# A change to a kernel

A Trainium2 kernel in raw Bass for eight cores. Each change is traced through the code before it is run; then its result is given, and at the end why.

## The inputs

From the reference program:

~~~python
D_MODEL = 1024
BATCH = 8
SEQ = 4096
DEPTH = 1
HEAD_DIM = 64
MIX_WIDTH = D_MODEL
ATTN_WIDTH = MIX_WIDTH // 2
SGU_WIDTH = MIX_WIDTH - ATTN_WIDTH
N_Q_HEADS = ATTN_WIDTH // HEAD_DIM
N_KV_HEADS = 2
Q_PER_KV = N_Q_HEADS // N_KV_HEADS
KV_WIDTH = N_KV_HEADS * HEAD_DIM
N_SGU_HEADS = 8
SGU_HEAD_DIM = SGU_WIDTH // N_SGU_HEADS
WINDOW = 128
BLOCK = 128
CHUNK = 128
NORM_EPS = 1e-5
NEG_INF = -1e30
SPLIT_SIZES = (ATTN_WIDTH, KV_WIDTH, KV_WIDTH, ATTN_WIDTH, SGU_WIDTH, SGU_WIDTH, SGU_WIDTH)
IN_WIDTH = sum(SPLIT_SIZES)
kernel_name = "hybrid_swa_sink_gmlp_parallel_heads"
def setup_inputs(seed: int = 0) -> dict:
    key = jax.random.key(seed)
    ks = jax.random.split(key, 12)
    f32 = jnp.float32
    x = jax.random.normal(ks[0], (BATCH, SEQ, D_MODEL), f32)
    norm_g = 1.0 + 0.02 * jax.random.normal(ks[1], (DEPTH, D_MODEL), f32)
    w_in = jax.random.normal(ks[2], (DEPTH, D_MODEL, IN_WIDTH), f32) * D_MODEL ** -0.5
    b_in = 0.02 * jax.random.normal(ks[3], (DEPTH, IN_WIDTH), f32)
    attn_sinks = 0.5 * jax.random.normal(ks[4], (DEPTH, N_Q_HEADS), f32)
    sgu_ln_g = 1.0 + 0.02 * jax.random.normal(ks[5], (DEPTH, SGU_WIDTH), f32)
    sgu_ln_b = 0.02 * jax.random.normal(ks[6], (DEPTH, SGU_WIDTH), f32)
    sgu_w = jax.random.normal(ks[7], (DEPTH, N_SGU_HEADS, CHUNK, CHUNK), f32) * CHUNK ** -0.5
    sgu_b = 1.0 + 0.02 * jax.random.normal(ks[8], (DEPTH, N_SGU_HEADS, CHUNK), f32)
    w_out = jax.random.normal(ks[9], (DEPTH, MIX_WIDTH, D_MODEL), f32) * MIX_WIDTH ** -0.5
    b_out = 0.02 * jax.random.normal(ks[10], (DEPTH, D_MODEL), f32)
    final_norm_g = 1.0 + 0.02 * jax.random.normal(ks[11], (D_MODEL,), f32)
    return {"x": x, "norm_g": norm_g, "w_in": w_in, "b_in": b_in,
            "attn_sinks": attn_sinks, "sgu_ln_g": sgu_ln_g, "sgu_ln_b": sgu_ln_b,
            "sgu_w": sgu_w, "sgu_b": sgu_b, "w_out": w_out, "b_out": b_out,
            "final_norm_g": final_norm_g}
~~~

## The kernel

This version passes the check below. Parts that the changes do not touch are left out, as marked.

~~~python
from contextlib import ExitStack
import itertools
import numpy as np
import ml_dtypes
import concourse.bass as bass
import concourse.mybir as mybir
from concourse.bass_utils import run_bass_kernel_spmd
F32 = mybir.dt.float32
BF16 = mybir.dt.bfloat16
AF = mybir.ActivationFunctionType
ALU = mybir.AluOpType
D = 1024
T = 4096
NCORES = 8
NT = T // 128
NS = T // 512
EPS = 1e-5
NCB = 22
CB_U, CB_VS, CB_ZS, CB_ZA, CB_Q, CB_K, CB_V = 0, 4, 8, 12, 16, 20, 21
PA_G, PA_BIAS, PA_ID, PA_W = 0, 8, 30, 94
PB_SINK, PB_LNB, PB_LNG, PB_BV, PB_MK, PB_MC, PB_W = 0, 4, 8, 12, 140, 332, 396
BLK_X, BLK_Y, BLK_Z = (0, 3), (1, 4), (2, 5)
S_BANK, V_BANK = 0, 4
POOL_W = ()
X1_BEHIND = (15, 16, 17, 18)
STIR = (24, 4)
LAST_PARTS = (512, 384, 128)
def build_program():
    nc = bass.Bass("TRN2", target_bir_lowering=False)
    def din(name, shape, dt=F32):
        return nc.dram_tensor(name, list(shape), dt, kind="ExternalInput").ap()
# ... lines 32 to 41 left out
    out_d = nc.dram_tensor("out", [T, D], F32, kind="ExternalOutput").ap()
    wout_v = wout_d.rearrange("(k p) c -> k p c", p=128)
    def x_rows(n):
        return x_d[n * 128:(n + 1) * 128, :]
    def out_rows(n):
        return out_d[n * 128:(n + 1) * 128, :]
    with ExitStack() as es:
        def sb(name, shape, dt):
            return es.enter_context(nc.sbuf_tensor(name, list(shape), dt))
        def sem(name):
            return es.enter_context(nc.semaphore(name))
# ... lines 53 to 66 left out
        PT = sb("PT", [128, 2, 1536], BF16)
        ET = sb("ET", [128, 2, 1536], BF16)
        LR = sb("LR", [128, 2, 512], F32)
# ... lines 70 to 75 left out
        WT = sb("WT_bf", [128, 8, 128], BF16)
# ... lines 77 to 94 left out
        pp = es.enter_context(nc.psum_tensor("pp", [128, 8, 512], F32))
# ... lines 96 to 116 left out
        d_mx = [sem(f"d_mx{i}") for i in range(4)]
        d_xt = [sem(f"d_xt{i}") for i in range(4)]
        d_wo = [sem(f"d_wo{i}") for i in range(8)]
        d_pa, d_pb, d_bvs, d_wT, d_bsB, d_bout, d_gf = (sem(n) for n in ("d_pa", "d_pb", "d_bvs", "d_wT", "d_bsB", "d_bout", "d_gf"))
        d_o = [sem(f"d_o{i}") for i in range(4)]
        d_end, d_end0, d_end1 = [sem(f"d_end{i}") for i in range(2, 6)], sem("d_end0"), sem("d_end1")
        at, used = {}, [0] * 8
        def bank(b):
            return pp[:, b, :]
        def stage(cb):
            i = cb % 8
            return xe[:, i, :] if i < 4 else mix32[:, (i - 4) * D:(i - 3) * D]
        def landed(cb):
            i = cb % 8
            return (d_xe[i] if i < 4 else d_mx[i - 4]), 16 * (cb // 8 + 1)
        def converted(cb):
            if cb in POOL_W:
                return s_wp, POOL_W.index(cb) + 1
            return s_wd, cb + 1 - sum(p < cb for p in POOL_W)
        def wide(st, tt):
            return xT[:, st % 2, :, tt * 128:(tt + 1) * 128]
        def kslot(n):
            return (n // 4 % 3) * 4 + n % 4
        def rsx_of(st, tt):
            return 4 * st + tt + 1 if st < 2 else 7 + st
        def blk(i):
            return slice(i * 256, (i + 1) * 256)
        def tensor(e):
            issued = {"scores": 0, "products": 0}
            def banks_free(banks):
                for b in banks:
                    if used[b]:
                        e.wait_ge(done[b], used[b])
            def take(name, b):
                used[b] += 1
                at[name] = (b, used[b])
                if used[b] > 1:
                    e.wait_ge(done[b], used[b] - 1)
                if b < V_BANK and issued["scores"]:
                    e.wait_ge(s_et, issued["scores"])
                if V_BANK <= b < V_BANK + 2 and issued["products"]:
                    e.wait_ge(s_ma, issued["products"])
            def stir(count):
                for _ in range(count):
                    e.matmul(bank(0), lhsT=zsT[:, 0, 0:128], rhs=zsT[:, 0, :], start=True, stop=True)
            def transposes(st, tt, b):
                take(("T", st, tt), b)
                e.wait_ge(s_xnd, 4 * st + tt + 1)
                out = bank(b).bitcast(BF16).rearrange("p (c t) -> p c t", c=8)
                for c in range(8):
                    i = e.transpose(out[:, c, :], xn[:, tt % 3, c * 128:(c + 1) * 128], ident)
                i.then_inc(full[b], 1)
            def need_w(cb):
                s, v = converted(cb)
                e.wait_ge(s, v)
            def need_xT(st, tt):
                if st < 2:
                    b, k = at["T", st, tt]
                    e.wait_ge(done[b], k)
                else:
                    e.wait_ge(d_xt[tt], 16 * (st - 1))
            def fm(name, st, cb, b):
                take((name, st), b)
                for k in range(8):
                    i = e.matmul(bank(b), lhsT=w_all[:, cb, k, :], rhs=xT[:, st % 2, k, :], start=(k == 0), stop=(k == 7))
                i.then_inc(full[b], 1)
            def by_tile(c, b, first, last):
                if first == 0:
                    take((f"u{c}", 0), b)
                    need_w(CB_U + c)
                for tt in range(first, last):
                    if c == 0:
                        need_xT(0, tt)
                    for k in range(8):
                        i = e.matmul(bank(b)[:, tt * 128:(tt + 1) * 128], lhsT=w_all[:, CB_U + c, k, :],
                                     rhs=xT[:, 0, k, tt * 128:(tt + 1) * 128], start=(k == 0), stop=(k == 7))
                if last == 4:
                    i.then_inc(full[b], 1)
            def vs_by_block():
                for tt in range(4):
                    take((f"vs{tt}", 0), 4 + tt)
                for c in range(4):
                    need_w(CB_VS + c)
                    for tt in range(4):
                        for k in range(8):
                            i = e.matmul(bank(4 + tt)[:, c * 128:(c + 1) * 128], lhsT=xT[:, 0, k, tt * 128:(tt + 1) * 128],
                                         rhs=w_all[:, CB_VS + c, k, :], start=(k == 0 and c == 0), stop=(k == 7),
                                         skip_group_check=True)
                        if c == 3:
                            i.then_inc(full[4 + tt], 1)
            def vs(st, tt, b):
                take((f"vs{tt}", st), b)
                for k in range(8):
                    i = e.matmul(bank(b), lhsT=wide(st, tt)[:, k, :], rhs=w_all[:, CB_VS:CB_VS + 4, k, :], start=(k == 0), stop=(k == 7))
                i.then_inc(full[b], 1)
            def values(st, b):
                take(("v", st), b)
                for tt in range(4):
                    for k in range(8):
                        i = e.matmul(bank(b)[:, tt * 128:(tt + 1) * 128], lhsT=wide(st, tt)[:, k, :], rhs=w_all[:, CB_V, k, :],
                                     start=(k == 0 and tt == 0), stop=(k == 7), skip_group_check=True)
                i.then_inc(full[b], 1)
            def scores(n):
                st, j = n // 4, n % 4
                if n:
                    e.wait_ge(s_et, n)
                banks_free(range(S_BANK, S_BANK + 4))
                issued["scores"] += 1
                if j == 0:
                    for name in ("q0", "q1", "q2", "q3", "k"):
                        b, k = at[name, st]
                        e.wait_ge(done[b], k)
                cur, prev = kslot(n), kslot(n - 1) if n else kslot(n)
                def quarter(i, g, slot, qh, keys, part):
                    r, q0 = slice(g * 64, (g + 1) * 64), j * 128 + qh * 64
                    return e.matmul(pp[part * 64:(part + 1) * 64, S_BANK + i // 3 * 2 + i % 3 // 2, i % 3 % 2 * 256:(i % 3 % 2 + 1) * 256],
                                    lhsT=kT[r, slot, keys * 64:(keys + 1) * 64], rhs=qT[r, st % 2, :, q0:q0 + 64],
                                    start=True, stop=True, skip_group_check=True)
                def kind_z(g):
                    quarter(BLK_Z[g], g, cur, 0, 0, 0)
                    return quarter(BLK_Z[g], g, prev, 1, 1, 1)
                def kind_x(g):
                    quarter(BLK_X[g], g, cur, 1, 0, 0)
                    return quarter(BLK_X[g], g, cur, 1, 1, 1)
                def kind_y(g):
                    quarter(BLK_Y[g], g, prev, 0, 0, 0)
                    return quarter(BLK_Y[g], g, prev, 0, 1, 1)
                kind_x(0), kind_x(1)
                kind_y(0), kind_y(1)
                kind_z(0)
                kind_z(1).then_inc(s_sc, 1)
            def products(n):
                p2, cur, prev = n % 2, kslot(n), kslot(n - 1)
                banks_free((V_BANK, V_BANK + 1))
                issued["products"] += 1
                if n == 0:
                    e.wait_ge(s_mk, 1)
                else:
                    e.wait_ge(s_fd, 2 * n)
                    e.wait_ge(s_ma, n)
                if n % 4 == 0:
                    b, k = at["v", n // 4]
                    e.wait_ge(done[b], k)
                def half(qh, what, g):
                    return pp[g * 64:(g + 1) * 64, V_BANK + qh, what * 256:(what + 1) * 256]
                def weights(what, slot, r, g):
                    return ones64[r, :] if what else v_r[r, slot, g * 64:(g + 1) * 64]
                for what in range(1 if n else 2):
                    for kh, slot in ((0, cur), (1, prev)) if n else ((0, cur),):
                        r = slice(kh * 64, (kh + 1) * 64)
                        for g in range(2):
                            e.matmul(half(kh, what, g), lhsT=weights(what, slot, r, g), rhs=PT[r, p2, blk(BLK_Z[g])], start=what == 0,
                                     stop=False, skip_group_check=True)
                for what in range(2):
                    for qh, where, slot in ((1, BLK_X, cur), (0, BLK_Y, prev)) if n else ((1, BLK_X, cur),):
                        for g in range(2):
                            i = e.matmul(half(qh, what, g), lhsT=weights(what, slot, slice(0, 128), g),
                                         rhs=(ET if what and n else PT)[:, p2, blk(where[g])],
                                         start=n == 0 and what == 0, stop=True, skip_group_check=True)
                i.then_inc(s_pv, 1)
            def mix(st, jj, b):
                take((f"mix{jj}", st), b)
                if jj == 0:
                    e.wait_ge(s_vl, 4 * st + 4)
                for pc in range(4):
                    for hh in range(2):
                        i = e.matmul(bank(b)[hh * 64:(hh + 1) * 64, pc * 128:(pc + 1) * 128], lhsT=vln[:, pc, (2 * jj + hh) * 64:(2 * jj + hh + 1) * 64],
                                     rhs=WT[:, 2 * jj + hh, :], start=(pc == 0), stop=True, skip_group_check=True)
                i.then_inc(full[b], 1)
            def cmat(b):
                take("cmat", b)
                e.wait_ge(s_WT, 1)
                for jj in range(4):
                    for hh in range(2):
                        i = e.matmul(bank(b)[hh * 64:(hh + 1) * 64, jj * 128:(jj + 1) * 128], lhsT=ones64[:, :], rhs=WT[:, 2 * jj + hh, :],
                                     start=(jj == 0), stop=True, skip_group_check=True)
                i.then_inc(full[b], 1)
            def out(n, hf, b, c0, width):
# ... lines 295 to 303 left out
                i.then_inc(full[b], 1)
            def half_out(n, hf, b):
                out(n, hf, b, 512 * hf, 512)
            e.wait_ge(s_zero, 1)
# ... lines 308 to 321 left out
            for c in range(4):
                need_w(CB_ZS + c)
                fm(f"zs{c}", 0, CB_ZS + c, c)
            for c in range(4):
                need_w(CB_ZA + c)
                fm(f"za{c}", 0, CB_ZA + c, 4 + c)
            need_w(CB_Q)
            fm("q0", 0, CB_Q, 0)
            transposes(1, 0, 6)
            need_w(CB_Q + 1)
            fm("q1", 0, CB_Q + 1, 1)
            transposes(1, 1, 7)
            need_xT(1, 0)
            vs(1, 0, 6)
            need_w(CB_Q + 2)
            fm("q2", 0, CB_Q + 2, 2)
            need_w(CB_Q + 3)
            fm("q3", 0, CB_Q + 3, 3)
            transposes(1, 2, 7)
            need_xT(1, 1)
            vs(1, 1, 6)
            need_w(CB_K)
            fm("k", 0, CB_K, 4)
            transposes(1, 3, 7)
            need_w(CB_V)
            values(0, 5)
            cmat(4)
            scores(0)
            need_xT(1, 2)
            vs(1, 2, 7)
            scores(1)
            need_xT(1, 3)
            fm("q0", 1, CB_Q, 6)
            products(0)
            fm("q1", 1, CB_Q + 1, 7)
            fm("q2", 1, CB_Q + 2, 6)
            scores(2)
            fm("q3", 1, CB_Q + 3, 7)
            products(1)
            mix(0, 0, 6)
            fm("k", 1, CB_K, 7)
            scores(3)
            mix(0, 1, 6)
            values(1, 7)
            products(2)
            mix(0, 2, 6)
            fm("u0", 1, CB_U, 0)
            fm("u1", 1, CB_U + 1, 1)
            mix(0, 3, 6)
            fm("u2", 1, CB_U + 2, 2)
            products(3)
            vs(1, 3, 3)
            fm("u3", 1, CB_U + 3, 7)
            fm("zs0", 1, CB_ZS, 6)
            fm("zs1", 1, CB_ZS + 1, 0)
            fm("zs2", 1, CB_ZS + 2, 1)
            fm("zs3", 1, CB_ZS + 3, 2)
            fm("za0", 1, CB_ZA, 3)
            fm("za1", 1, CB_ZA + 1, 4)
            fm("za2", 1, CB_ZA + 2, 5)
            fm("za3", 1, CB_ZA + 3, 7)
            scores(4)
            for st in range(1, NS - 1):
                n, o, x1 = 4 * st, 4 * (st - 1), st + 1
                for tt in range(4):
                    need_xT(x1, tt)
                fm("q0", x1, CB_Q, 6)
                if st == 1:
                    fm("q1", x1, CB_Q + 1, 7)
                scores(n + 1)
                if st == 1:
                    fm("q2", x1, CB_Q + 2, 6)
                products(n)
                mix(st, 0, 7)
                if st > 1:
                    fm("q1", x1, CB_Q + 1, 6)
                    fm("q2", x1, CB_Q + 2, 0)
                if st == 1:
                    for k in range(8):
                        e.wait_ge(d_wo[k], 16)
                if st == 1:
                    fm("q3", x1, CB_Q + 3, 0)
                half_out(o, 0, 1)
                half_out(o, 1, 6)
                scores(n + 2)
                products(n + 1)
                mix(st, 1, 7)
                if st > 1:
                    fm("q3", x1, CB_Q + 3, 6)
                fm("k", x1, CB_K, 0 if st > 1 else 6)
                half_out(o + 1, 0, 1)
                half_out(o + 1, 1, 6)
                scores(n + 3)
                products(n + 2)
                mix(st, 2, 7)
                values(x1, 6)
                half_out(o + 2, 0, 0)
                half_out(o + 2, 1, 1)
                half_out(o + 3, 0, 6)
                scores(n + 4)
                products(n + 3)
                mix(st, 3, 7)
                half_out(o + 3, 1, 6)
                fm("u0", x1, CB_U, 0)
                fm("u1", x1, CB_U + 1, 1)
                vs(x1, 0, 7)
                fm("u2", x1, CB_U + 2, 2)
                vs(x1, 1, 3)
                fm("u3", x1, CB_U + 3, 6)
                vs(x1, 2, 4)
                vs(x1, 3, 5)
                fm("zs0", x1, CB_ZS, 7)
                fm("zs1", x1, CB_ZS + 1, 0)
                fm("zs2", x1, CB_ZS + 2, 1)
                fm("zs3", x1, CB_ZS + 3, 2)
                fm("za0", x1, CB_ZA, 3)
                fm("za1", x1, CB_ZA + 1, 4)
                fm("za2", x1, CB_ZA + 2, 0)
                fm("za3", x1, CB_ZA + 3, 7)
            st, o = NS - 1, 4 * (NS - 2)
            n = 4 * st
            half_out(o, 0, 6)
            scores(n + 1)
            products(n)
            mix(st, 0, 7)
            half_out(o, 1, 6)
            half_out(o + 1, 0, 0)
            mix(st, 1, 7)
            half_out(o + 1, 1, 6)
            scores(n + 2)
            products(n + 1)
            mix(st, 2, 7)
            half_out(o + 2, 0, 6)
            half_out(o + 2, 1, 0)
            half_out(o + 3, 0, 6)
            mix(st, 3, 7)
            scores(n + 3)
            products(n + 2)
            half_out(o + 3, 1, 7)
            half_out(n, 0, 0)
            half_out(n, 1, 6)
            half_out(n + 1, 0, 7)
            products(n + 3)
            half_out(n + 1, 1, 1)
            half_out(n + 2, 0, 2)
            half_out(n + 2, 1, 3)
            out(n + 3, 0, 0, 0, 512)
            out(n + 3, 1, 7, 512, 384)
            out(n + 3, 2, 6, 896, 128)
        def scalar(e):
            warmed = itertools.count(1)
            def warm(func):
                c = next(warmed)
                e.activation(out=dmy[:, c:c + 1], in_=dmy[:, 0:1], func=func)
            squared = {"x": 0, "o": 0, "last": None}
            def into_junk(which):
                if squared["last"]:
                    e.wait_ge(s_sqx if squared["last"] == "x" else s_sqo, squared[squared["last"]])
                squared[which] += 1
                squared["last"] = which
            def square_x(st, tt):
                e.wait_ge(d_xa[tt], 16 * (st + 1))
                into_junk("x")
                e.activation(out=junk[:], in_=xa[:, tt, :], func=AF.Square, accum_out=st_ss[:, st % 2, tt:tt + 1]).then_inc(s_sqx, 1)
            def copy_T(st, tt):
                b, k = at["T", st, tt]
                e.wait_ge(full[b], k)
                e.activation(out=wide(st, tt), in_=bank(b).bitcast(BF16).rearrange("p (c t) -> p c t", c=8), func=AF.Copy).then_inc(done[b], 1)
            def fm(name, st, cb, dst, func):
                b, k = at[name, st]
                e.wait_ge(full[b], k)
                e.activation(out=dst, in_=bank(b), func=func, bias=bias_fm[:, cb:cb + 1]).then_inc(done[b], 1)
            def q(st, c):
                fm(f"q{c}", st, CB_Q + c, qT[:, st % 2, c, :], AF.Identity)
            def k(st):
                ks = (st % 3) * 4
                fm("k", st, CB_K, kT[:, ks:ks + 4, :].rearrange("p a b -> p (a b)"), AF.Identity)
            def gelu_u(st, c):
                if st:
                    e.wait_ge(s_ms, 4 * (st - 1) + c + 1)
                fm(f"u{c}", st, CB_U + c, uT[:, c, :], AF.Gelu)
            def gelu_vs(st, tt):
                b, k = at[f"vs{tt}", st]
                e.wait_ge(done[b], k)
                vb = tt
                e.activation(out=vs_f[:, vb, :], in_=vs_f[:, vb, :], func=AF.Gelu).then_inc(s_gv, 1)
            def silu_zs(st, c):
                if st:
                    e.wait_ge(s_uz, 4 * (st - 1) + c + 1)
                fm(f"zs{c}", st, CB_ZS + c, zsT[:, c, :], AF.Silu)
            def silu_za(st, c):
                if st and c == 0:
                    e.wait_ge(s_za, 4 * st)
                fm(f"za{c}", st, CB_ZA + c, zaT[:, c, :], AF.Silu)
            def exp_s(n):
                e.wait_ge(s_sc, n + 1)
                if n > 1:
                    e.wait_ge(s_pv, n - 1)
                e.activation(out=ET[:, n % 2, :].rearrange("p (g b) -> p g b", g=2),
                             in_=pp[:, S_BANK:S_BANK + 4, :].rearrange("p (g a) b -> p g (a b)", g=2)[:, :, 0:768], func=AF.Exp,
                             scale=0.125).then_inc(s_et, 1)
# ... lines 523 to 545 left out
            square_x(0, 3)
            copy_T(0, 2)
            copy_T(0, 3)
            for c in range(4):
                gelu_u(0, c)
# ... lines 551 to 560 left out
            silu_za(0, 1)
            square_x(1, 1)
            silu_za(0, 2)
            silu_za(0, 3)
            q(0, 0)
            copy_T(1, 0)
            square_x(1, 2)
            warm(AF.Exp)
            q(0, 1)
            copy_T(1, 1)
            square_x(1, 3)
            e.wait_ge(d_pb, 16)
            e.activation(out=esink[:], in_=sinks, func=AF.Exp).then_inc(s_es, 1)
            q(0, 2)
            q(0, 3)
            copy_T(1, 2)
            k(0)
            copy_T(1, 3)
            e.wait_ge(s_es, 1)
            exp_s(0)
            exp_s(1)
            q(1, 0)
            inverse(0)
            q(1, 1)
            q(1, 2)
            exp_s(2)
            q(1, 3)
            inverse(1)
            k(1)
            exp_s(3)
            square_x(2, 0)
            square_x(2, 1)
            inverse(2)
# ... lines 594 to 615 left out
            silu_za(1, 3)
            for st in range(1, NS - 1):
                n, o, x1 = 4 * st, 4 * (st - 1), st + 1
                more = st + 3 < NS
                warm(AF.Exp)
                if st == 1:
# ... lines 622 to 627 left out
                if st > 1:
                    q(x1, 1)
                    q(x1, 2)
                else:
                    q(x1, 3)
                    square_x(3, 2)
# ... lines 634 to 700 left out
        LAST = NT - 1
# ... lines 702 to 728 left out
            e.wait_ge(s_gfm, 1)
            e.wait_ge(s_root, 8)
            e.activation(out=last_x, in_=last_x, func=AF.Copy, scale=st_fr[:, 3:4]).then_inc(s_yl, 1)
            e.wait_ge(s_yl, 1)
            e.dma_start(out=out_rows(LAST)[:, 0:512], in_=last_x).then_inc(d_end0, 16)
        def vector(e):
            def convert(cb):
                s, v = landed(cb)
                e.wait_ge(s, v)
                e.tensor_tensor(out=w_all[:, cb, :, :], in0=stage(cb).rearrange("p (k c) -> p k c", k=8),
                                in1=gcol.unsqueeze(2).to_broadcast([128, 8, 128]), op=ALU.mult).then_inc(s_wd, 1)
            def scale_x(st, tt):
                e.wait_ge(s_rsx, rsx_of(st, tt))
                if st or tt == 3:
                    ot, ow = (st, 0) if tt == 3 else (st - 1, tt or 3)
                    if ot > 1:
                        e.wait_ge(d_xt[ow], 16 * (ot - 1))
                    else:
                        b, k = at["T", ot, ow]
                        e.wait_ge(full[b], k)
                e.tensor_scalar(out=xn[:, tt % 3, :], in0=xa[:, tt, :], scalar1=st_rs[:, st % 2, tt:tt + 1], scalar2=None,
                                op0=ALU.mult).then_inc(s_xnd, 1)
            def copy_T(st, tt):
                b, k = at["T", st, tt]
                e.wait_ge(full[b], k)
                e.tensor_copy(out=wide(st, tt), in_=bank(b).bitcast(BF16).rearrange("p (c t) -> p c t", c=8)).then_inc(done[b], 1)
            def q(st, c):
                b, k = at[f"q{c}", st]
                e.wait_ge(full[b], k)
                e.tensor_scalar(out=qT[:, st % 2, c, :], in0=bank(b), scalar1=bias_fm[:, CB_Q + c:CB_Q + c + 1], scalar2=None,
                                op0=ALU.add).then_inc(done[b], 1)
            def v(st):
                b, k = at["v", st]
                ks = (st % 3) * 4
                e.wait_ge(full[b], k)
                e.tensor_tensor(out=v_r[:, ks:ks + 4, :], in0=bank(b).rearrange("p (a c) -> p a c", a=4),
                                in1=bv_bc.unsqueeze(1).to_broadcast([128, 4, 128]), op=ALU.add).then_inc(done[b], 1)
            def vs_bias(st, tt):
                b, k = at[f"vs{tt}", st]
                e.wait_ge(full[b], k)
                if st:
                    e.wait_ge(s_vl, 4 * st + tt - 3)
                e.tensor_tensor(out=vs_f[:, tt, :], in0=bank(b), in1=bvs[:], op=ALU.add).then_inc(done[b], 1)
            def vs_stats(st, tt):
                t = 4 * st + tt
                e.wait_ge(s_gv, t + 1)
                e.bn_stats(out=st_bn[:, t % 4, :], in_=vs_f[:, t % 4, :]).then_inc(s_bn, 1)
            def vs_aggr(st, tt):
                t = 4 * st + tt
                e.wait_ge(s_bn, t + 1)
                e.bn_aggr(out=st_mv[:, t % 4, :], in_=st_bn[:, t % 4, :]).then_inc(s_mv, 1)
            def vs_norm(st, tt):
                t = 4 * st + tt
                if st and tt == 0:
                    b, k = at["mix3", st - 1]
                    e.wait_ge(full[b], k)
                e.wait_ge(s_lr, t + 1)
                e.tensor_scalar(out=vln[:, tt, :], in0=vs_f[:, t % 4, :], scalar1=st_mv[:, t % 4, 0:1], scalar2=st_lr[:, t % 4:t % 4 + 1],
                                op0=ALU.subtract, op1=ALU.mult).then_inc(s_vl, 1)
            def gate(st, c):
# ... lines 789 to 792 left out
                e.tensor_tensor(out=uT[:, c, :], in0=uT[:, c, :], in1=zsT[:, c, :], op=ALU.mult).then_inc(s_uz, 1)
            def mixed(st, jj):
                b, k = at[f"mix{jj}", st]
                t = 4 * st + jj
                e.wait_ge(full[b], k)
                if t > 1:
                    e.wait_ge(s_ms, t - 1)
                e.scalar_tensor_tensor(out=sgt[:, jj % 2, :].rearrange("p (c t) -> p c t", c=4), in0=bank(b).rearrange("p (c t) -> p c t", c=4),
                                       scalar=lng[:, jj:jj + 1], in1=Cmat[:, jj, :].unsqueeze(1).to_broadcast([128, 4, 128]),
                                       op0=ALU.mult, op1=ALU.add).then_inc(done[b], 1)
            def mask(n):
                e.wait_ge(s_et, n + 1)
                if n > 1:
                    e.wait_ge(s_pv, n - 1)
                to, of = (t[:, n % 2, :].rearrange("p (i c q) -> p i c q", i=6, c=4) for t in (PT, ET))
                m = mask6.rearrange("p (i q) -> p i q", i=6).unsqueeze(2).to_broadcast([128, 6, 4, 64])
                e.tensor_tensor(out=to, in0=of, in1=m, op=ALU.mult).then_inc(s_mk, 1)
            def fold(n):
                e.wait_ge(s_mk, n + 1)
                for rows, where in ((slice(64, 128), BLK_X), (slice(0, 64), BLK_Y)):
                    to, z = (t[rows, n % 2, :].rearrange("p (i q) -> p i q", i=6) for t in (ET, PT))
                    pick, rest = (slice(w[0], w[1] + 1, w[1] - w[0]) for w in (where, BLK_Z))
                    e.tensor_tensor(out=to[:, pick], in0=z[:, pick], in1=z[:, rest], op=ALU.add).then_inc(s_fd, 1)
            def gated(n):
                st, j, lb = n // 4, n % 4, n % 2
                e.wait_ge(s_za, n + 1)
                if st > 1 and j == 0:
                    b, k = at["o1", 4 * (st - 2) + 3]
                    e.wait_ge(full[b], k)
                e.tensor_tensor(out=mixT[:, st % 2, 0:4, j * 128:(j + 1) * 128].rearrange("p c (h q) -> p h c q", h=2),
                                in0=pp[:, V_BANK:V_BANK + 2, 0:256].rearrange("p h (c q) -> p h c q", c=4),
                                in1=LR[:, lb, :].rearrange("p (c h q) -> p h c q", c=4, h=2), op=ALU.mult).then_inc(s_ma, 1)
            def residual(n, hf, buf, c0, width):
                b, k = at[f"o{hf}", n]
                if hf == 0 and n < NT - 4:
                    e.wait_ge(s_bo, n + 1)
                elif hf == 0:
                    e.wait_ge(s_bl, n - NT + 5)
                e.wait_ge(full[b], k)
                e.tensor_tensor(out=buf[:, n % 4, c0:c0 + width], in0=bank(b)[:, 0:width], in1=buf[:, n % 4, c0:c0 + width],
                                op=ALU.add).then_inc(done[b], 1)
            def halves(n, hf):
                residual(n, hf, xe if n < NT - 4 else xa, 512 * hf, 512)
            def with_bias(n):
                if n < NT - 4:
                    e.wait_ge(d_xe[n % 4], 48 + 16 * (n // 4 + 1))
                    if n == 0:
                        e.wait_ge(d_bout, 16)
                    e.tensor_tensor(out=xe[:, n % 4, :], in0=xe[:, n % 4, :], in1=bout[:], op=ALU.add).then_inc(s_bo, 1)
                else:
                    e.wait_ge(s_xnd, n + 1)
                    e.tensor_tensor(out=xa[:, n % 4, :], in0=xa[:, n % 4, :], in1=bout[:], op=ALU.add).then_inc(s_bl, 1)
            def normed(n):
                if n == 0:
                    e.wait_ge(d_gf, 16)
                e.wait_ge(s_fr, n + 1)
                e.scalar_tensor_tensor(out=xe[:, n % 4, :], in0=xe[:, n % 4, :], scalar=st_fr[:, n % 4:n % 4 + 1], in1=gf[:],
                                       op0=ALU.mult, op1=ALU.mult).then_inc(s_y, 1)
            def normed_last(n, c0=0, width=D):
                s = n % 4
                e.wait_ge(s_root, 2 * s + 2)
                c = slice(c0, c0 + width)
                e.scalar_tensor_tensor(out=xa[:, s, c], in0=xa[:, s, c], scalar=st_fr[:, s:s + 1], in1=gf[:, c],
                                       op0=ALU.mult, op1=ALU.mult).then_inc(s_yd, 1)
            def gates(n):
                if n == 0:
                    for c in range(4):
                        b, k = at[f"za{c}", 0]
                        e.wait_ge(done[b], k)
                e.wait_ge(s_er, n + 1)
                e.tensor_tensor(out=LR[:, n % 2, :].rearrange("p (c q) -> p c q", c=4), in0=LR[:, n % 2, :].rearrange("p (c q) -> p c q", c=4),
                                in1=zaT[:, :, n * 128:(n + 1) * 128], op=ALU.mult).then_inc(s_za, 1)
            def WT_bf():
                e.wait_ge(d_wT, 16)
                e.wait_ge(d_pb, 16)
                e.tensor_tensor(out=WT[:], in0=stage_wT, in1=mask_c.unsqueeze(1).to_broadcast([128, 8, 128]), op=ALU.mult).then_inc(s_WT, 1)
            def Cmat_of():
                b, k = at["cmat"]
                e.wait_ge(d_bsB, 16)
                e.wait_ge(full[b], k)
                for jj in range(4):
                    i = e.scalar_tensor_tensor(out=Cmat[:, jj, :], in0=bank(b)[:, jj * 128:(jj + 1) * 128], scalar=lnb[:, jj:jj + 1],
                                               in1=Cmat[:, jj, :], op0=ALU.mult, op1=ALU.add)
                i.then_inc(done[b], 1)
            e.memset(zsT[:, 0, :], 0.0).then_inc(s_zero, 1)
            e.wait_ge(d_pa, 16)
            scale_x(0, 0)
            copy_T(0, 0)
            scale_x(0, 1)
            copy_T(0, 1)
            scale_x(0, 2)
            convert(0)
            scale_x(0, 3)
            for cb in range(1, 11):
                convert(cb)
            e.wait_ge(d_bvs, 16)
            vs_bias(0, 0)
            convert(11)
            vs_bias(0, 1)
            vs_bias(0, 2)
            convert(12)
            vs_bias(0, 3)
            convert(13)
            vs_stats(0, 0)
            vs_aggr(0, 0)
            convert(14)
            vs_stats(0, 1)
            vs_aggr(0, 1)
            convert(15)
            vs_stats(0, 2)
            vs_aggr(0, 2)
            convert(16)
            scale_x(1, 0)
            convert(17)
            vs_stats(0, 3)
            vs_aggr(0, 3)
            scale_x(1, 1)
            convert(18)
            vs_norm(0, 0)
            convert(19)
            scale_x(1, 2)
            vs_bias(1, 0)
            convert(20)
            scale_x(1, 3)
            vs_norm(0, 1)
            convert(21)
            vs_bias(1, 1)
            WT_bf()
            v(0)
            Cmat_of()
            vs_norm(0, 2)
            vs_norm(0, 3)
            mask(0)
            vs_bias(1, 2)
            mask(1)
            fold(1)
            for c in range(4):
                gate(0, c)
            gates(0)
            gated(0)
            mask(2)
            fold(2)
            mixed(0, 0)
            gates(1)
            gated(1)
            mixed(0, 1)
            mask(3)
            fold(3)
            v(1)
            mixed(0, 2)
            gates(2)
            gated(2)
            with_bias(0)
            with_bias(1)
            mixed(0, 3)
            scale_x(2, 0)
            gates(3)
            gated(3)
            vs_bias(1, 3)
            scale_x(2, 1)
            scale_x(2, 2)
# ... lines 954 to 970 left out
            with_bias(2)
            for st in range(1, NS - 1):
                n, o, x1 = 4 * st, 4 * (st - 1), st + 1
                def early(tt):
# ... lines 975 to 1001 left out
                else:
                    early(2)
                    gated(n + 1)
                    halves(o + 1, 0)
                    halves(o + 1, 1)
                    early(3)
                mask(n + 3)
                fold(n + 3)
                mixed(st, 2)
                v(x1)
                gated(n + 2)
                halves(o + 2, 0)
                halves(o + 2, 1)
                if st == 1:
                    early(0)
                halves(o + 3, 0)
                normed(o)
                mask(n + 4)
                fold(n + 4)
                mixed(st, 3)
                halves(o + 3, 1)
                if st == 1:
                    early(1)
                normed(o + 1)
                if st == 1:
                    early(2)
                gated(n + 3)
                vs_bias(x1, 0)
                if st == 1:
                    early(3)
                normed(o + 2)
                vs_stats(x1, 0)
                vs_aggr(x1, 0)
                vs_bias(x1, 1)
                normed(o + 3)
                vs_norm(x1, 0)
                vs_stats(x1, 1)
                vs_aggr(x1, 1)
                vs_bias(x1, 2)
                vs_norm(x1, 1)
                vs_stats(x1, 2)
                vs_aggr(x1, 2)
                vs_bias(x1, 3)
                vs_norm(x1, 2)
                vs_stats(x1, 3)
                vs_aggr(x1, 3)
                with_bias(n)
                vs_norm(x1, 3)
                gate(x1, 0)
                gate(x1, 1)
                with_bias(n + 1)
                gate(x1, 2)
                with_bias(n + 2)
                gate(x1, 3)
                if st + 2 < NS:
                    q(st + 2, 0)
                with_bias(n + 3)
            st, o = NS - 1, 4 * (NS - 2)
            n = 4 * st
            halves(o, 0)
            mask(n + 1)
            fold(n + 1)
            mixed(st, 0)
            halves(o, 1)
            gated(n)
            halves(o + 1, 0)
            mixed(st, 1)
            halves(o + 1, 1)
            normed(o)
            mask(n + 2)
            halves(o + 2, 0)
            mixed(st, 2)
            gated(n + 1)
            halves(o + 2, 1)
            fold(n + 2)
            halves(o + 3, 0)
            mixed(st, 3)
            mask(n + 3)
            halves(o + 3, 1)
            fold(n + 3)
            gated(n + 2)
            halves(n, 0)
            normed(o + 1)
            halves(n, 1)
            normed(o + 2)
            halves(n + 1, 0)
            halves(n + 1, 1)
            gated(n + 3)
            normed(o + 3)
            normed_last(n)
            halves(n + 2, 0)
            halves(n + 2, 1)
            normed_last(n + 1)
            residual(n + 3, 0, xa, 0, 512)
            residual(n + 3, 1, xa, 512, 384)
            par = LAST % 2
            b, k = at["o2", LAST]
            width = LAST_PARTS[2]
            e.wait_ge(full[b], k)
            e.wait_ge(s_ms, NT)
            e.tensor_tensor(out=last_y, in0=bank(b)[:, 0:width], in1=xa[:, 3, D - width:], op=ALU.add).then_inc(s_lasty, 1)
            e.tensor_tensor(out=bank(b)[:, 0:width], in0=bank(b)[:, 0:width], in1=xa[:, 3, D - width:], op=ALU.add).then_inc(s_lasty, 1)
            e.wait_ge(s_lasty, 2)
            e.scalar_tensor_tensor(out=bank(b)[:, width:2 * width], in0=bank(b)[:, 0:width], scalar=1.0 / D, in1=last_y, op0=ALU.mult,
                                   op1=ALU.mult, accum_out=st_ms[:, par, 2:3]).then_inc(s_lasty, 1)
            normed_last(n + 2, 0, 512)
# ... lines 1108 to 1118 left out
        def gpsimd(e):
# ... lines 1120 to 1126 left out
            def rstd_vs(st, tt):
                t = 4 * st + tt
                v = t % 4
                e.wait_ge(s_mv, t + 1)
                e.tensor_scalar(out=st_ve[:, v:v + 1], in0=st_mv[:, v, 1:2], scalar1=1.0, scalar2=EPS, op0=ALU.mult,
                                op1=ALU.add).then_inc(s_ve, 1)
                e.wait_ge(s_ve, t + 1)
                e.tensor_tensor(out=st_lr[:, v:v + 1], in0=st_ve[:, v:v + 1], in1=nh[:, 0:1], op=ALU.pow).then_inc(s_lr, 1)
            def rstd_o(n):
                s = n % 4
                e.wait_ge(s_sqo, n + 1)
                e.tensor_scalar(out=st_fm[:, s:s + 1], in0=st_fs[:, s:s + 1], scalar1=1.0 / D, scalar2=EPS, op0=ALU.mult,
                                op1=ALU.add).then_inc(s_fm, 1)
                e.wait_ge(s_fm, n + 1)
                e.tensor_tensor(out=st_fr[:, s:s + 1], in0=st_fm[:, s:s + 1], in1=nh[:, 0:1], op=ALU.pow).then_inc(s_fr, 1)
            def sgu(st, jj):
                b, k = at[f"mix{jj}", st]
                if st > 1 and jj == 0:
                    ob, ok = at["o1", 4 * (st - 2) + 3]
                    e.wait_ge(full[ob], ok)
                e.wait_ge(s_uz, 4 * st + jj + 1)
                e.wait_ge(done[b], k)
                e.tensor_tensor(out=mixT[:, st % 2, 4 + jj, :], in0=sgt[:, jj % 2, :], in1=uT[:, jj, :], op=ALU.mult).then_inc(s_ms, 1)
            def gates(n):
                st, j, lb = n // 4, n % 4, n % 2
                if j == 0:
                    for c in range(4):
                        b, k = at[f"za{c}", st]
                        e.wait_ge(done[b], k)
                e.wait_ge(s_er, n + 1)
                e.tensor_tensor(out=LR[:, lb, :].rearrange("p (c q) -> p c q", c=4), in0=LR[:, lb, :].rearrange("p (c q) -> p c q", c=4),
                                in1=zaT[:, :, j * 128:(j + 1) * 128], op=ALU.mult).then_inc(s_za, 1)
            def load_w_out(k):
                e.dma_start(out=w_out[:, k, :], in_=wout_v[k]).then_inc(d_wo[k], 16)
# ... lines 1161 to 1179 left out
            for k in range(8):
                load_w_out(k)
            sgu(0, 0)
            sgu(0, 1)
            rstd_x(2, 0, 4)
            sgu(0, 2)
            sgu(0, 3)
            rstd_vs(1, 0)
            rstd_vs(1, 1)
            rstd_vs(1, 2)
            rstd_vs(1, 3)
            for st in range(1, NS - 1):
                n, o, x1 = 4 * st, 4 * (st - 1), st + 1
                if st > 1 and st + 2 < NS:
                    rstd_x(st + 2, 0, 4)
                gates(n)
                sgu(st, 0)
                gates(n + 1)
                if st == 1:
                    rstd_x(st + 2, 0, 4)
                sgu(st, 1)
                rstd_o(o)
                gates(n + 2)
                sgu(st, 2)
                rstd_o(o + 1)
                gates(n + 3)
                sgu(st, 3)
                rstd_o(o + 2)
                rstd_o(o + 3)
                rstd_vs(x1, 0)
                rstd_vs(x1, 1)
                rstd_vs(x1, 2)
                rstd_vs(x1, 3)
            st, o = NS - 1, 4 * (NS - 2)
            n = 4 * st
            gates(n)
            sgu(st, 0)
            rstd_o(o)
            sgu(st, 1)
            gates(n + 1)
            sgu(st, 2)
            rstd_o(o + 1)
            sgu(st, 3)
            rstd_o(o + 2)
            gates(n + 2)
            rstd_o(o + 3)
            gates(n + 3)
            e.wait_ge(s_sqo, NT - 1)
            e.tensor_scalar(out=st_fm[:, 2:3], in0=st_ms[:, LAST % 2, 3:4], scalar1=1.0 / D, scalar2=EPS, op0=ALU.mult,
                            op1=ALU.add).then_inc(s_fm, 1)
            b, k = at["o0", LAST]
            e.wait_ge(done[b], k)
            e.wait_ge(s_ms, NT)
            e.tensor_tensor(out=last_x, in0=xa[:, 3, 0:512], in1=gf[:, 0:512], op=ALU.mult).then_inc(s_gfm, 1)
        def sync(e):
            def load_x(st, tt):
                if st:
                    e.wait_ge(s_xnd, 4 * (st - 1) + tt + 1)
                e.dma_start(out=xa[:, tt, :], in_=x_rows(4 * st + tt)).then_inc(d_xa[tt], 16)
            def load_w(cb):
                if cb >= 8:
                    s, v = converted(cb - 8)
                    e.wait_ge(s, v)
                e.dma_start(out=stage(cb), in_=win_d[cb]).then_inc(landed(cb)[0], 16)
            def load_xe(n):
                s = n % 4
                if n < 4:
                    c, v = converted(16 + s)
                    e.wait_ge(c, v)
                else:
                    e.wait_ge(d_o[s], 16 * (n // 4))
                e.dma_start(out=xe[:, s, :], in_=x_rows(n)).then_inc(d_xe[s], 16)
            def turn(st, tt):
                if tt == 0:
                    b, k = at["v" if st == 2 else "za3", st - 2]
                    e.wait_ge(full[b], k)
                e.wait_ge(s_xnd, 4 * st + tt + 1)
                e.dma_start_transpose(out=wide(st, tt), in_=xn[:, tt % 3, :]).then_inc(d_xt[tt], 16)
            def store(n):
                e.wait_ge(s_y, n + 1)
                e.dma_start(out=out_rows(n), in_=xe[:, n % 4, :]).then_inc(d_o[n % 4], 16)
            for tt in range(4):
                load_x(0, tt)
            for cb in range(NCB):
                load_w(cb)
                if cb == 2:
                    e.dma_start(out=bvs[:], in_=bvs_d).then_inc(d_bvs, 16)
                if cb in X1_BEHIND:
                    load_x(1, X1_BEHIND.index(cb))
                if cb == 19:
                    e.dma_start(out=pb[:], in_=pb_d).then_inc(d_pb, 16)
            e.dma_start(out=stage_wT, in_=wT_d).then_inc(d_wT, 16)
            e.dma_start(out=Cmat[:], in_=bsB_d).then_inc(d_bsB, 16)
            for tt in range(4):
                load_x(2, tt)
            e.wait_ge(d_wo[3], 16)
            e.dma_start(out=bout[:], in_=bout_d).then_inc(d_bout, 16)
            load_xe(0)
            load_xe(1)
            load_xe(2)
            load_xe(3)
            e.dma_start(out=gf[:], in_=gf_d).then_inc(d_gf, 16)
            for tt in range(4):
                turn(2, tt)
                load_x(3, tt)
            for st in range(1, NS - 1):
                n, o = 4 * st, 4 * (st - 1)
                if st + 2 < NS:
                    for tt in range(4):
                        turn(st + 2, tt)
                        if st + 3 < NS:
                            load_x(st + 3, tt)
                        if st == 1 and tt in (0, 2):
                            store(o + tt // 2)
                if st > 1:
# ... lines 1295 to 1301 left out
                load_xe(n + 3)
            o, n = 4 * (NS - 2), 4 * (NS - 1)
            store(o)
            store(o + 1)
# ... lines 1306 to 1317 left out
            for s in range(4):
                e.wait_ge(d_o[s], 16 * (NS - 1))
                e.wait_ge(d_end[s], 16)
            e.wait_ge(d_end0, 16)
# ... lines 1322 to 1348 left out
    def words(m):
        return np.ascontiguousarray(m.astype(ml_dtypes.bfloat16)).view(f32)
# ... lines 1351 to 1359 left out
_NC_CACHE = {}
# ... lines 1361 to 1375 left out
~~~

## The check

Each version is built for the chip and then run in the instruction-level simulator with its race detector on. The run must end, and the outputs must be finite and agree with the reference within bounds. A version can fail by a data race, a semaphore race, a deadlock, NaN or inf, wrong values, a read of memory that it has not written, or a refusal by the build. The simulator fills memory that was never written with NaN and refuses most reads of bytes that still belong to an earlier tile. The race detector takes semaphore waits and drains, with what follows from them, as order. Queue order serves between TensorE's matmuls and transposes, except in the row-tile case below; on another engine it does not order a compute instruction's write after an earlier compute instruction's read, whatever the distance. It also counts as data races, when nothing orders them, two engines on one PSUM bank and 32-partition quadrant, reads included; two matmuls from different row tiles of one tiling mode into one bank and quadrant; and two Pool instructions in which different Q7 cores both read or both write the same 16 partitions, the cores being counted from each operand's start partition. A wait on an engine's compute instruction covers its earlier compute instructions. Most reads of SBUF or PSUM bytes last written under another tensor's name are refused, padding included.

## Change 1, to the kernel above

~~~diff
--- before.py
+++ after.py
@@ -135,6 +135,10 @@
             return s_wd, cb + 1 - sum(p < cb for p in POOL_W)
         def wide(st, tt):
             return xT[:, st % 2, :, tt * 128:(tt + 1) * 128]
+        def by_dma(st, tt):
+            return st > 1 or (st == 1 and tt > 1)
+        def turned(st, tt):
+            return d_xt[tt], 16 * (st if tt > 1 else st - 1)
         def kslot(n):
             return (n // 4 % 3) * 4 + n % 4
         def rsx_of(st, tt):
@@ -170,11 +174,12 @@
                 s, v = converted(cb)
                 e.wait_ge(s, v)
             def need_xT(st, tt):
-                if st < 2:
+                if by_dma(st, tt):
+                    s, v = turned(st, tt)
+                    e.wait_ge(s, v)
+                else:
                     b, k = at["T", st, tt]
                     e.wait_ge(done[b], k)
-                else:
-                    e.wait_ge(d_xt[tt], 16 * (st - 1))
             def fm(name, st, cb, b):
                 take((name, st), b)
                 for k in range(8):
@@ -337,42 +342,40 @@
             fm("q2", 0, CB_Q + 2, 2)
             need_w(CB_Q + 3)
             fm("q3", 0, CB_Q + 3, 3)
-            transposes(1, 2, 7)
             need_xT(1, 1)
-            vs(1, 1, 6)
+            vs(1, 1, 7)
             need_w(CB_K)
             fm("k", 0, CB_K, 4)
-            transposes(1, 3, 7)
             need_w(CB_V)
             values(0, 5)
+            scores(0)
             cmat(4)
-            scores(0)
             need_xT(1, 2)
-            vs(1, 2, 7)
+            vs(1, 2, 6)
             scores(1)
             need_xT(1, 3)
-            fm("q0", 1, CB_Q, 6)
+            fm("q0", 1, CB_Q, 7)
             products(0)
-            fm("q1", 1, CB_Q + 1, 7)
-            fm("q2", 1, CB_Q + 2, 6)
+            fm("q1", 1, CB_Q + 1, 6)
+            fm("q2", 1, CB_Q + 2, 7)
             scores(2)
-            fm("q3", 1, CB_Q + 3, 7)
+            fm("q3", 1, CB_Q + 3, 6)
             products(1)
-            mix(0, 0, 6)
-            fm("k", 1, CB_K, 7)
+            mix(0, 0, 7)
+            fm("k", 1, CB_K, 6)
             scores(3)
-            mix(0, 1, 6)
-            values(1, 7)
+            mix(0, 1, 7)
+            values(1, 6)
             products(2)
-            mix(0, 2, 6)
+            mix(0, 2, 7)
             fm("u0", 1, CB_U, 0)
             fm("u1", 1, CB_U + 1, 1)
-            mix(0, 3, 6)
+            mix(0, 3, 7)
             fm("u2", 1, CB_U + 2, 2)
             products(3)
             vs(1, 3, 3)
-            fm("u3", 1, CB_U + 3, 7)
-            fm("zs0", 1, CB_ZS, 6)
+            fm("u3", 1, CB_U + 3, 6)
+            fm("zs0", 1, CB_ZS, 7)
             fm("zs1", 1, CB_ZS + 1, 0)
             fm("zs2", 1, CB_ZS + 2, 1)
             fm("zs3", 1, CB_ZS + 3, 2)
@@ -437,24 +440,25 @@
                 fm("za0", x1, CB_ZA, 3)
                 fm("za1", x1, CB_ZA + 1, 4)
                 fm("za2", x1, CB_ZA + 2, 0)
+                if st == NS - 2:
+                    mix(x1, 0, 1)
+                    mix(x1, 1, 2)
                 fm("za3", x1, CB_ZA + 3, 7)
             st, o = NS - 1, 4 * (NS - 2)
             n = 4 * st
             half_out(o, 0, 6)
             scores(n + 1)
             products(n)
-            mix(st, 0, 7)
+            mix(st, 2, 7)
             half_out(o, 1, 6)
-            half_out(o + 1, 0, 0)
-            mix(st, 1, 7)
+            half_out(o + 1, 0, 7)
             half_out(o + 1, 1, 6)
             scores(n + 2)
             products(n + 1)
-            mix(st, 2, 7)
+            mix(st, 3, 7)
             half_out(o + 2, 0, 6)
-            half_out(o + 2, 1, 0)
+            half_out(o + 2, 1, 7)
             half_out(o + 3, 0, 6)
-            mix(st, 3, 7)
             scores(n + 3)
             products(n + 2)
             half_out(o + 3, 1, 7)
@@ -573,9 +577,7 @@
             e.activation(out=esink[:], in_=sinks, func=AF.Exp).then_inc(s_es, 1)
             q(0, 2)
             q(0, 3)
-            copy_T(1, 2)
             k(0)
-            copy_T(1, 3)
             e.wait_ge(s_es, 1)
             exp_s(0)
             exp_s(1)
@@ -741,8 +743,9 @@
                 e.wait_ge(s_rsx, rsx_of(st, tt))
                 if st or tt == 3:
                     ot, ow = (st, 0) if tt == 3 else (st - 1, tt or 3)
-                    if ot > 1:
-                        e.wait_ge(d_xt[ow], 16 * (ot - 1))
+                    if by_dma(ot, ow):
+                        s, v = turned(ot, ow)
+                        e.wait_ge(s, v)
                     else:
                         b, k = at["T", ot, ow]
                         e.wait_ge(full[b], k)
@@ -911,13 +914,13 @@
             vs_norm(0, 0)
             convert(19)
             scale_x(1, 2)
-            vs_bias(1, 0)
             convert(20)
             scale_x(1, 3)
+            convert(21)
+            vs_bias(1, 0)
+            WT_bf()
             vs_norm(0, 1)
-            convert(21)
             vs_bias(1, 1)
-            WT_bf()
             v(0)
             Cmat_of()
             vs_norm(0, 2)
@@ -1056,40 +1059,41 @@
                 if st + 2 < NS:
                     q(st + 2, 0)
                 with_bias(n + 3)
+                if st == NS - 2:
+                    mixed(x1, 0)
+                    mixed(x1, 1)
             st, o = NS - 1, 4 * (NS - 2)
             n = 4 * st
             halves(o, 0)
+            mixed(st, 2)
             mask(n + 1)
             fold(n + 1)
-            mixed(st, 0)
             halves(o, 1)
+            halves(o + 1, 0)
             gated(n)
-            halves(o + 1, 0)
-            mixed(st, 1)
             halves(o + 1, 1)
+            mixed(st, 3)
+            mask(n + 2)
+            fold(n + 2)
+            halves(o + 2, 0)
+            halves(o + 2, 1)
+            gated(n + 1)
             normed(o)
-            mask(n + 2)
-            halves(o + 2, 0)
-            mixed(st, 2)
-            gated(n + 1)
-            halves(o + 2, 1)
-            fold(n + 2)
             halves(o + 3, 0)
-            mixed(st, 3)
             mask(n + 3)
             halves(o + 3, 1)
             fold(n + 3)
+            normed(o + 1)
             gated(n + 2)
             halves(n, 0)
-            normed(o + 1)
             halves(n, 1)
             normed(o + 2)
             halves(n + 1, 0)
             halves(n + 1, 1)
             gated(n + 3)
             normed(o + 3)
+            halves(n + 2, 0)
             normed_last(n)
-            halves(n + 2, 0)
             halves(n + 2, 1)
             normed_last(n + 1)
             residual(n + 3, 0, xa, 0, 512)
@@ -1212,16 +1216,16 @@
                 rstd_vs(x1, 3)
             st, o = NS - 1, 4 * (NS - 2)
             n = 4 * st
+            sgu(st, 0)
+            sgu(st, 1)
             gates(n)
-            sgu(st, 0)
+            sgu(st, 2)
             rstd_o(o)
-            sgu(st, 1)
             gates(n + 1)
-            sgu(st, 2)
+            sgu(st, 3)
             rstd_o(o + 1)
-            sgu(st, 3)
+            gates(n + 2)
             rstd_o(o + 2)
-            gates(n + 2)
             rstd_o(o + 3)
             gates(n + 3)
             e.wait_ge(s_sqo, NT - 1)
@@ -1250,7 +1254,7 @@
                     e.wait_ge(d_o[s], 16 * (n // 4))
                 e.dma_start(out=xe[:, s, :], in_=x_rows(n)).then_inc(d_xe[s], 16)
             def turn(st, tt):
-                if tt == 0:
+                if st > 1 and tt == 0:
                     b, k = at["v" if st == 2 else "za3", st - 2]
                     e.wait_ge(full[b], k)
                 e.wait_ge(s_xnd, 4 * st + tt + 1)
@@ -1270,6 +1274,8 @@
                     e.dma_start(out=pb[:], in_=pb_d).then_inc(d_pb, 16)
             e.dma_start(out=stage_wT, in_=wT_d).then_inc(d_wT, 16)
             e.dma_start(out=Cmat[:], in_=bsB_d).then_inc(d_bsB, 16)
+            turn(1, 2)
+            turn(1, 3)
             for tt in range(4):
                 load_x(2, tt)
             e.wait_ge(d_wo[3], 16)
~~~

### Trace

1. Hunks in order.
- New helpers `by_dma` and `turned`: tiles (1,2) and (1,3) count as DMA tiles; `d_xt[2]` and `d_xt[3]` thresholds move up by 16.
- `need_xT`: chooses by `by_dma`.
- PE start: `transposes(1,2,7)` and `transposes(1,3,7)` removed, `scores(0)` before `cmat(4)`, banks 6 and 7 swapped up to `zs0`.
- PE end: `mix(7,0)` in bank 1 and `mix(7,1)` in bank 2, before `za3`; of the later outs, `half_out(o + 1, 0)` and `half_out(o + 2, 1)` rebanked from 0 onto 7.
- Scalar: `copy_T(1,2)` and `copy_T(1,3)` removed.
- Vector: `scale_x` waits, start order, two `mixed` at the end of st=6, tail order.
- Pool: tail order.
- Sync: `turn(1,2)` and `turn(1,3)` after the `Cmat` load; the bank wait in `turn` only for st>1.

2. `turned` counts. `d_xt[2]`: `turn(1,2)` brings 16, `turn(2,2)` 32, `turn(3,2)` 48, `turn(7,2)` 112. `turned(st,2)` gives 16·st, which matches. `d_xt[0]`: `turn(2,0)` brings 16 and `turned(2,0)` gives 16·(2−1); it matches, as does tt=1.

3. Can two turns be in flight on one semaphore? `turn(2,2)` waits `s_xnd` ≥ 11, i.e. `scale_x(2,2)`. Its predecessor is (1,2), and it waits `d_xt[2]` ≥ 16. `turn(2,3)` waits `s_xnd` ≥ 12, after `scale_x(2,0)`, whose predecessor (1,3) gives `d_xt[3]` ≥ 16. A middle trip: `scale_x(5,0)` waits `d_xt[3]` ≥ 64, which is `turn(4,3)`. One increment at a time on each semaphore.

4. `xn` slots. (1,2) is in slot 2 and (1,3) in slot 0. `scale_x(1,3)` rewrites slot 0 after `full` of T(1,0). `scale_x(2,0)` rewrites it after `d_xt[3]` ≥ 16, and `scale_x(2,2)` rewrites slot 2 after `d_xt[2]` ≥ 16. `scale_x(2,1)` still uses `at["T",1,1]`, which exists. No printed line reads the vanished T(1,2) or T(1,3).

5. `xT` half 1, columns 256–511. These DMAs are its first writers in that range, so the missing bank wait guards nothing there. Readers are `vs(1,2,6)` behind `need_xT(1,2)`, then `q0` behind `need_xT(1,3)`; later PE readers are behind those waits on the same queue. `turn(3,tt)` overwrites the half after `full` of `za3` of st=1. The operand form is that of the other turns: 2-byte data, 128 partitions, SBUF destination, issued from SP. All printed transposes share SP, so the Trainium skill's corruption by two transpose streams does not arise.

6. Does SP stall in a cycle? `turn(1,2)` needs `scale_x(1,2)`, hence `square_x(1,2)`, which stands behind `copy_T(1,0)` on Scalar. That needs `transposes(1,0,6)` and `scale_x(1,0)`, after `convert(16)`. `turn(1,3)` needs `square_x(1,3)`, behind `copy_T(1,1)`, fed by `transposes(1,1,7)`. Weight loads, `pb` and `wT` are already issued ahead of the turns, so Vector's converts and `WT_bf` need nothing behind them on SP. `rstd_x` is partly left out; its order is unchanged by the diff.

7. Vector start. `vs_bias(1,0)` wants `s_vl` ≥ 1: `vs_norm(0,0)` precedes it. `vs_bias(1,1)` wants 2: `vs_norm(0,1)` now sits just ahead of it. `vs_bias(1,2)` wants 3: `vs_norm(0,2)` is earlier. PE's `vs(1,1,7)` now waits only for `copy_T(1,1)`, and `vs(1,2,6)` waits for `vs_bias(1,0)`, which needs `vs(1,0,6)` and the `s_vl` ≥ 1 above. No loop forms.

8. `scores(0)` before `cmat(4)`. `scores(0)` waits q0–q3 and k done; banks 0–3 are free by the same waits. `cmat(4)` takes bank 4 after `done` of k. `products(0)` then waits `done` of banks 4 and 5, i.e. `Cmat_of` and `v(0)`. One lost order: `exp_s(0)` was formerly behind `s_WT` through `cmat`. Could `stage_wT` share bytes with `ET`? Its declaration is left out. If it were in `LR` (4096 bytes, the same size) or `PT`, the first writer would be behind `Cmat_of`, or behind `s_mk` after it, and `Cmat_of` waits for a `cmat` that waited `s_WT`. Only an `ET` home would expose the read; this stays unknown.

9. Banks 6 and 7 through st=0. Bank 6: vs0, vs2, q1, q3, k, v, u3. Bank 7: T(1,1), vs1, q0, q2, mix0–mix3, zs0. Each `take` waits the preceding `done`. Consumers in order: Scalar q(1,0), q(1,1), q(1,2), q(1,3), k(1); Vector `mixed(0,0)`, `mixed(0,1)`, `v(1)`, `mixed(0,2)`, `mixed(0,3)`. `values(1,6)` waits k(1), and `mix(0,2,7)` waits `mixed(0,1)`, both earlier in their streams. The next trip's `q0` in bank 6 waits u3. This passes.

10. Early mixes at st=6, x1=7. `mix(7,0,1)` waits zs2 done, `s_et` ≥ 29 and `s_vl` ≥ 32 (`vs_norm(7,3)`). `vs_norm(7,3)` needs `gelu_vs(7,3)`, `vs_bias(7,3)` and Pool's `rstd_vs(7,3)`. Does any of these need `za3`, now behind the mix on PE? `rstd_vs` follows `rstd_o(23)`; `za1` in bank 4 waits `vs_bias(7,2)`, which follows `normed(23)`, so `square_o(23)` already had to precede `silu_za(7,1)`. The same chain puts `gelu_vs(7,1)` before it. Where `gelu_vs(7,2)` and `gelu_vs(7,3)` stand is in left-out Scalar lines; after `silu_za(7,3)` they would close a cycle. A Gelu group ahead of the Silu group is the natural reading, but it is not printed.

11. The two `mixed` calls stand after `with_bias(27)` and `gate(7,3)`, neither of which shows a need for later PE work (`gate` partly left out). They want `s_ms` ≥ 27 and 28: `sgu(6,2)` and `sgu(6,3)`. `scores(29)` runs `banks_free(0..3)` and so waits both `mixed`, which keeps PE writes and Vector reads of banks 1 and 2 apart.

12. Tail, trip by trip. Pool `sgu(7,0)` waits `full` of o1(23), `s_uz` ≥ 29 and the mix done; `sgu(7,1)` follows. `mixed(7,2)` wants `s_ms` ≥ 29 and `mixed(7,3)` wants 30: both Pool instructions stand before `gates(28)`. `products(29)` wants `s_ma` ≥ 29: `gated(28)`, after `halves(25,0)`, whose PE part comes before `scores(30)`. `products(30)` wants `gated(29)`, which needs `gates(29)`, behind `rstd_o(24)`, needing `halves(24,1)`. `products(31)` wants `gated(30)`, needing `gates(30)` behind `rstd_o(25)` and `sgu(7,3)`; all their sources are earlier. `fold(30)` needs only `mask(30)`.

13. Tail banks. Bank 7: za3, mix2, out(25,0), mix3, out(26,1), out(27,1). Vector consumes them in that order. Bank 6: out(24,0), (24,1), (25,1), (26,0), (27,0); likewise. `halves(30,0)` ahead of `normed_last(28)` needs only `half_out(30,0,2)`, whose bank 2 awaits `mixed(7,1)` and `s_et` ≥ 32. The orders of `s_ms`, `s_ma`, `s_za` and `s_fd` are unchanged. The order of squares and roots on Scalar is left out; no printed dependence turns backwards.

14. Weighing. The riskiest new access is the DMA write of `xT` half 1 with its reuse of `xn`, closed by `turned` in `need_xT` and `scale_x`. Two unseen points remain: the home of `stage_wT` and the place of `gelu_vs(7,3)`. The printed lines show no fault, so a pass is forecast, with a deadlock at the early mixes or a race on `ET` as the lesser possibilities.

Verdict before the run: it passes the check (chance of passing: 78 in 100).

### Result

The version passed the check.

## Why change 1 passed

A near version deadlocked:

~~~text
DeadlockException: Deadlock detected!
simulate(): machine quiescent with 5 timeline(s) still parked — deadlock:
  Core 0: DVE waits for an instruction of its own.
  Core 0: DVE is stuck at I-5450 (EventSemaphore, just before kernel.py:774): s_vl (Sem132) is 1 and must be >= 2. DVE I-5455 (TensorScalarPtr, kernel.py:789) would add 1, but comes 5 instructions after this wait, on the same engine; 30 more instructions would add to it.
  Core 0: PE is stuck at I-651 (EventSemaphore, just before kernel.py:186): done7 (Sem115) is 4 and must be >= 5. DVE I-5451 (TensorTensor, kernel.py:774) would add 1, but comes 1 instruction after I-5450, where DVE is stuck; 58 more instructions would add to it.
[cut]
~~~

From that version to this one:

~~~diff
--- before.py
+++ after.py
@@ -920,7 +920,7 @@
             vs_bias(1, 0)
             WT_bf()
+            vs_norm(0, 1)
             vs_bias(1, 1)
             v(0)
-            vs_norm(0, 1)
             Cmat_of()
             vs_norm(0, 2)
~~~

The place where the near version broke was Vector's start order. `vs_bias(st, tt)` waits `s_vl` ≥ `4 * st + tt - 3`, so `vs_bias(1, 1)` needs 2, and only `vs_norm` raises `s_vl`, on the same engine. Vector runs its stream in order, so `vs_norm(0, 0)` and `vs_norm(0, 1)` must both stand earlier. In this version `vs_norm(0, 1)` stands directly before `vs_bias(1, 1)`.

The near version put it after `v(0)`. Its run stopped with `s_vl` at 1 and 2 wanted; the message says the increment "comes 5 instructions after this wait, on the same engine". That is `vs_norm(0, 1)` behind `vs_bias(1, 1)` and `v(0)` with the waits between. PE then parked on `done7`, 4 of 5. The wait is that of `fm("q0", 1, CB_Q, 7)`, the next taker of bank 7 after `vs(1, 1, 7)`. Before `vs(1, 1, 7)` come vs_by_block's tile 3, `za3` and T(1,1); the count of five implies one more start-up use in the left-out lines. The missing release is the `vs_bias(1, 1)` that never ran.

The rule comes from the code and the message: an engine cannot satisfy its own earlier wait from a later instruction. The passing kernel had `vs_norm(0, 1)` before `vs_bias(1, 1)` too, with `convert(21)` between.

On a chip. No chip run of this version is shown, and a pass in the simulator leaves that open.

The trace in hindsight. The forecast was right. Step 7 covered the place where the near version failed: it counted `s_vl` thresholds 1, 2 and 3 against the `vs_norm` calls and saw that `vs_norm(0, 1)` "now sits just ahead of it".

No step that carries the forecast is found false. Step 13 slips twice without effect: `za3` in bank 7 is released by `silu_za` on Scalar, not by Vector, and `halves(30,0)` needs more than its `half_out`, since `residual` also waits `s_bl` ≥ 3 there.

Step 10 rested on left-out Scalar lines for `gelu_vs(7,2)` and `gelu_vs(7,3)`; the run ended, so no cycle closes there. Step 8 left open whether `stage_wT` lies in `ET`; the clean race detector settles that no unordered access was reported. Steps 6 and 13 leaned on left-out `rstd_x` and root lines, and the pass clears them in the simulator only.

To carry over. When a start-up sequence on one in-order engine is reshuffled, recount each wait on a semaphore that the same engine raises, and check that enough of its own increments stand earlier in that stream.
